# A change to a kernel

A Trainium2 kernel in raw Bass. Each change is traced through the code before it is run; then its result is given, and at the end why.

## The inputs

From the reference program:

~~~python
D_MODEL = 1024
BATCH = 1
SEQ = 512
DEPTH = 2
GRID_W = 64
CTX_LEN = 256
EPS = 1e-6
N_MOD = 6
F32 = jnp.float32
SSD_HEADS = 8
SSD_HEAD_DIM = 64
SSD_INNER = SSD_HEADS * SSD_HEAD_DIM
SSD_GROUPS = 2
SSD_STATE = 64
SSD_CONV_W = 3
SSD_CHUNK = 128
SSD_CONV_DIM = SSD_INNER + 2 * SSD_GROUPS * SSD_STATE
DIFF_HEADS = 4
DIFF_QK_DIM = 32
DIFF_V_DIM = 2 * DIFF_QK_DIM
DIFF_INNER = DIFF_HEADS * DIFF_V_DIM
MLA_HEADS = 4
MLA_Q_LORA = 192
MLA_KV_LORA = 128
MLA_NOPE = 64
MLA_ROPE = 32
MLA_V = 64
MLA_INNER = MLA_HEADS * MLA_V
MIX_WIDTH = SSD_INNER + DIFF_INNER + MLA_INNER
SSD_COLS = 2 * SSD_INNER + 2 * SSD_GROUPS * SSD_STATE + 2 * SSD_HEADS
DIFF_COLS = 3 * DIFF_HEADS * DIFF_V_DIM
MLA_COLS = MLA_Q_LORA + MLA_KV_LORA + MLA_ROPE
IN_COLS = SSD_COLS + DIFF_COLS + MLA_COLS
N_EXPERTS = 16
EC_CAPACITY = 2
EXPERT_FF = 1024
ROPE_BASE = 10000.0
Q_BLOCK = 128
kernel_name = 'hybrid_ssd_diffattn_mla_ecmoe_dit'
~~~

The reference program's inputs, by name, type and shape:

~~~text
x: float32 [1, 512, 1024]
c: float32 [1, 1024]
ctx: float32 [1, 256, 1024]
c_ctx: float32 [1024]
ada_w: float32 [2, 1024, 6144]
ada_b: float32 [2, 6144]
norm_mix_pre: float32 [2, 1024]
norm_mix_post: float32 [2, 1024]
norm_ffn_pre: float32 [2, 1024]
norm_ffn_post: float32 [2, 1024]
w_in: float32 [2, 1024, 2416]
ssd_conv_w: float32 [2, 3, 768]
ssd_conv_b: float32 [2, 768]
ssd_a_log: float32 [2, 2, 8]
ssd_dt_bias: float32 [2, 2, 8]
ssd_d: float32 [2, 8]
ssd_norm: float32 [2, 512]
diff_lam_q1: float32 [2, 32]
diff_lam_k1: float32 [2, 32]
diff_lam_q2: float32 [2, 32]
diff_lam_k2: float32 [2, 32]
diff_subln: float32 [2, 64]
mla_q_norm: float32 [2, 192]
mla_w_q_up: float32 [2, 192, 384]
mla_kv_norm: float32 [2, 128]
mla_w_kv_up: float32 [2, 128, 512]
w_out: float32 [2, 1024, 1024]
router_w: float32 [2, 1024, 16]
router_b: float32 [2, 16]
w_gate: float32 [2, 16, 1024, 1024]
w_up: float32 [2, 16, 1024, 1024]
w_down: float32 [2, 16, 1024, 1024]
~~~

## The kernel

This version passes the check below. Parts that the changes do not touch are left out, as marked.

~~~python
import itertools
import math
from contextlib import ExitStack
import numpy as np
import concourse.bass as bass
from concourse import mybir
ALU = mybir.AluOpType
ACT = mybir.ActivationFunctionType
F32 = mybir.dt.float32
U32 = mybir.dt.uint32
AX_X = mybir.AxisListType.X
AX_XY = mybir.AxisListType.XY
P = 128
D = 1024
KD = D // P
DEPTH = 2
CTX, SEQ, GRID_W = 256, 512, 64
# ... lines 18 to 21 left out
SH, SP, SG, SN = 8, 64, 2, 64
HPG = SH // SG
SI = SH * SP
CONV_T = (SI + 2 * SG * SN) // P
DH, DQ, DV = 4, 32, 64
MH, MQL, MKL, MN, MR, MV = 4, 192, 128, 64, 32, 64
MQK = MN + MR
# ... lines 29 to 34 left out
NE, FF = 16, 1024
CAP_L, CAP_C = 2 * SEQ // NE, 2 * CTX // NE
# ... lines 37 to 44 left out
SILU_AT = 6
K_ID, K_TRU, K_TRL, K_ROT, K_ONE = (i * P for i in range(5))
K_COS = 5 * P
K_SIN = K_COS + SEQ
K_EPS = K_SIN + SEQ
K_MAP = K_EPS + 1
K_TWO = K_MAP + 4
K_SEG = K_TWO + 8
K_GRP = K_SEG + 7
K_ROW = K_GRP + SG
K_SEL = K_ROW + 3
K_END = K_SEL + NE
R_ADAB, R_MPRE, R_FPRE, R_MPOST, R_FPOST = 0, 48, 56, 64, 72
R_CW, R_CB, R_QN, R_KVN, R_SN, R_SUB, R_C = 80, 98, 104, 106, 107, 111, 112
# ... lines 59 to 125 left out
    at, n = {}, 0
# ... lines 127 to 273 left out
    def filled(self, j, turn=0):
        return self.s_full[j % NSLOT], turn + (j // NSLOT + 1)
    def freed(self, j, turn=0):
        return self.s_free[j % NSLOT], turn + (j // NSLOT + 1)
    def empty(self, j, turn=0):
# ... lines 279 to 282 left out
    def next(self, sem, k=1):
        self.n[sem.name] = self.n.get(sem.name, 0) + k
        return sem, self.n[sem.name]
# ... lines 286 to 288 left out
def build(nc, T, out):
    JOB = JOBS
    with ExitStack() as ctx:
        def sb(name, cols, dt=F32):
            return ctx.enter_context(nc.sbuf_tensor(name, [P, cols], dt))
        def sem(name):
            return ctx.enter_context(nc.semaphore(name))
        ring = [sb(f"ring{i}", KD * BLK) for i in range(RING)]
        X = sb("resid", NT * D)
        K = sb("const", K_END)
# ... lines 299 to 311 left out
        small = sb("small", 488)
        dummy = sb("mark", 8)
        ssum, rstd = sb("ssum", 64), sb("rstd", 64)
# ... lines 315 to 318 left out
        A = sb("arena", arena_cols)
# ... lines 320 to 326 left out
        J = Slots(ps, [sem(f"ps_full{i}") for i in range(NSLOT)], [sem(f"ps_free{i}") for i in range(NSLOT)],
                  (s_load, 16 * N_FIRST))
        dve_step, act_step = sem("dve_step"), sem("act_step")
        dve_ph, act_ph, pool_ph = sem("dve_phase"), sem("act_phase"), sem("pool_phase")
        s_hsc, s_no = sem("context_rows_stored"), sem("row_numbers_loaded")
        S = {n: sem(n) for n in [
# ... lines 333 to 337 left out
            "cb_full", "cb_out", "seg_full_f", "seg_full_b", "seg_out_f", "seg_out_b", "z_full", "z_out", "z_ready",
            "y_full", "y_out", "rec_full", "rec_out", "gated", "dt_floor", "dt_log", "log_ready", "cb_dots", "x_ready", "coef_ready", "x_rstd", "ac_ready",
# ... lines 340 to 346 stand in the diff
        s_fzero, s_hst = sem("sum_rows_zeroed"), sem("rows_stored")
        got_lat, got_ctx = ([sem(f"got_{n}{i}") for i in range(2)] for n in ("lat", "ctx"))
        put_lat, put_ctx = sem("put_lat"), sem("put_ctx")
        def kc(c, n=P):
            return K[:, c:c + n]
        ident, ones, eps = kc(K_ID), kc(K_ONE), K[:, K_EPS:K_EPS + 1]
        def Xt(t):
            return X[:, t * D:(t + 1) * D]
        def ar(at, n):
            assert at + n <= arena_cols, (at, n)
            return A[:, at:at + n]
# ... lines 358 to 375 left out
        KH = [ar(a2 + (6 + h) * TOK, TOK) for h in range(DH)]
        QH = [X[:, h * TOK:(h + 1) * TOK] for h in range(DH)]
# ... lines 378 to 393 left out
        XB = view(xr(0, CONV_T * TOK), m=CONV_T)
# ... lines 395 to 416 left out
        rn, rn2 = ar(a1 + 10 * D, D), ar(a1 + 11 * D, D)
        htok = view(ar(0, NT * D), t=NT)
# ... lines 419 to 424 stand in the diff
        aT = [ar(b1 + i * 256, 256) for i in range(2)]
        aT_c = [ar(16704, 256), ar(15584, 256)]
        ex, idu, gv = ar(15360, 6 * NE), ar(15456, CAP_L), ar(15520, CAP_L)
        slotr = ar(15584, 6 * P)
        slots, rows, nearer_ = ar(16352, 6 * 48), ar(16640, 3 * NE), ar(16688, NE)
# ... lines 430 to 438 left out
        mod3 = mod[:, :].rearrange("p (m s) -> p m s", s=2)
        cA, cF, cGm, cGf = (coef[:, 16 * i:16 * i + 16].rearrange("p (k s) -> p k s", s=2) for i in range(4))
# ... lines 441 to 443 left out
        rows_hbm = nc.dram_tensor("normed_rows", (TOK, D), F32).ap()
# ... lines 445 to 448 left out
        y_l, got_l, xl, hT_l = ([ar(m0 + 1024 * n + i * 512, 512) for i in range(2)] for n in range(4))
        hid_l = ar(m0 + 4608, 512)
# ... lines 451 to 454 left out
        def sum_piece(px, n):
            i, p = divmod(n, 2 * (NT - CT))
            t, hf = divmod(p, 2)
            return (px[1][:, 0:512], px[2][:, 0:512], px[3][:, 512:1024])[n % 3], i, t, hf
        def expert_banks(l):
            return [J.tile(JOB[l, "lg"] + i) for i in range(NSLOT)]
# ... lines 461 to 467 stand in the diff
                      "a": ((0, 4, ar(0, 4096)),),
# ... lines 469 to 475 stand in the diff
        TURNS = [[len(earlier_blocks(l, n)) + 1 for n in range(6 * NE)] for l in range(DEPTH)]
        def expert_block(l, n):
            b, turn = HOMES[l][n], TURNS[l][n]
# ... lines 479 to 488 left out
        def small_loads(load, l, pack_to=None, rows_to=None, ups_to=None):
            pk = pack[:, l * P:(l + 1) * P]
            def rows(at, src, n):
# ... lines 492 to 530 left out
        def _(sp):
# ... lines 532 to 630 left out
            for t in range(CT, NT):
                sp.wait_ge(S["out_ready"], t - CT + 1)
                sp.dma_start(out[0, (t - CT) * P:(t - CT + 1) * P, :], Xt(t)).then_inc(s_out, 16)
            sp.wait_ge(s_out, 16 * (NT - CT))
        @block.gpsimd
        def _(pool):
# ... lines 637 to 639 left out
            pool.memset(small[:, :], 0.0).then_inc(s_zero, 1)
# ... lines 641 to 644 left out
                    pool.wait_ge(*g.next(s))
            halves_in, quarters_in = (rows_hbm.rearrange("t (a n) -> (t a) n", a=a) for a in (2, 4))
# ... lines 647 to 652 stand in the diff
                pool.indirect_dma_start(got_c[e % 2], None, quarters_in[0:4 * CTX, :], at_rows(e, NE)).then_inc(got_ctx[e % 2], 16)
            def add_context_rows(l, e):
# ... lines 655 to 669 left out
            for l in range(DEPTH):
# ... lines 671 to 720 left out
                for i, t in enumerate(q):
# ... lines 722 to 726 left out
                    if l == DEPTH - 1:
                        pool.wait_ge(S["x_ready"], 2 * (stored(l) - nq) + i + 1)
                        pool.dma_start(x_hbm[t * P:(t + 1) * P, :], Xt(t)).then_inc(s_xst, 16)
                    pool.wait_ge(S["xn_ready"], (l + 1) * NT + stored(l) - nq + i + 1)
                    pool.dma_start(rows_hbm[t * P:(t + 1) * P, :], htok[:, t - q[0], :])\
# ... lines 732 to 743 stand in the diff
                    if e >= 4 and l < DEPTH - 1:
                        add_context_rows(l, e - 4)
# ... lines 746 to 750 left out
                if l < DEPTH - 1:
                    pool.wait_ge(S["gu_lat"], NE * (l + 1))
# ... lines 753 to 767 left out
        def _(act):
# ... lines 769 to 798 left out
            def rows_out(l, part):
                j, dst = rows_job(l, part, 0), mrow[(3 * l + part) % 2][:, :]
                if j is None:
                    act.wait_ge(half_used, rows_signalled(l, part, 3))
                    act.activation(dst, J.tile(ada_job(l, part, 0))[:, 0:BLK], ACT.Copy).then_inc(S["mod_rows"], 1)
                else:
                    act.wait_ge(*J.filled(j))
                    act.activation(dst, J.tile(j)[:, 0:BLK], ACT.Copy).then_inc(*J.free(j))
            def columns_out(l, part):
                j = ada_job(l, part, 3)
                act.wait_ge(*J.filled(j))
                act.activation(mraw[:, 32 * part:32 * part + 32].rearrange("p (b c s) -> p b c s", b=4, s=2),
                               J.tile(j)[:, BLK:BLK + 32].rearrange("p (c b s) -> p b c s", c=4, s=2), ACT.Copy)\
                    .then_inc(*J.free(j))
            def residual_rstd(t0, t1):
                r = slice(56 + t0, 56 + t1)
                act.activation(rstd[:, r], ssum[:, r], ACT.Ln, bias=eps, scale=1.0 / D).then_inc(act_step, 1)
# ... lines 816 to 823 stand in the diff
                for b in range(2):
                    for c in (0, 64):
                        ins = act.activation(dsts[2 * m + b][c:c + 64, 0:CTX], src[64 * b:64 * b + 64, :], ACT.Copy, scale=scale)
                return ins
            def context_latents_out(l):
# ... lines 829 to 832 left out
                act.activation(MT[0][:, :, lc:MLA_COLS], two[:, :, lc:MLA_COLS], ACT.Copy).then_inc(*J.free(j))
# ... lines 834 to 856 left out
            for l in range(DEPTH):
# ... lines 858 to 868 left out
                for m in range(4):
                    j, scale = jb("qk") + m, DQ ** -0.5 if m < 2 else 1.0
# ... lines 871 to 913 left out
                    copy_out(PT_d[u % 2][:, 0:nk], J.tile(unit("turn", u))[:, 0:nk], unit("turn", u))
# ... lines 915 to 922 left out
                def turned_latents(i):
# ... lines 924 to 926 left out
                    for s, (dst, r0, r1, col) in enumerate(((cq0, 0, P, R_QN), (cq1, 0, MQL - P, R_QN + 1),
# ... lines 928 to 930 left out
                        ins = act.activation(dst[r0:r1, i * 256:i * 256 + 256].rearrange("p (b n) -> p b n", b=2),
                                             v4[r0:r1, :, s, :], ACT.Copy,
                                             scale=1.0 if col is None else pc[r0:r1, col:col + 1])
# ... lines 934 to 966 left out
                    copy_out(PT_m[u % 4][:, 0:nk], J.tile(pair("turn", u))[:, 0:nk], pair("turn", u))
# ... lines 968 to 992 left out
                for m in range(CONV_T):
# ... lines 994 to 996 left out
                    act.activation(XB[:, m, on], J.tile(j)[:, on], ACT.Identity, bias=pc[:, R_CB + m:R_CB + m + 1],
                                   scale=pc[:, R_CW + CONV_T + m:R_CW + CONV_T + m + 1]).then_inc(S["conv_mid"], 1)
# ... lines 999 to 1011 left out
                act.activation(CR, J.tile(jb("acT"))[:, 0:TOK], ACT.Identity, bias=K[:, K_SEG + 4:K_SEG + 5],
                               scale=K[:, K_SEG + 5:K_SEG + 6]).then_inc(*J.free(jb("acT")))
                act.wait_ge(*J.filled(jb("acT") + 1))
                act.activation(CL, J.tile(jb("acT") + 1)[:, 0:TOK], ACT.Identity, bias=K[:, K_SEG + 5:K_SEG + 6],
                               scale=K[:, K_SEG + 6:K_SEG + 7]).then_inc(*J.free(jb("acT") + 1))
# ... lines 1017 to 1024 left out
                def gate_squares(c):
# ... lines 1026 to 1031 left out
                    if completed(c, q):
                        at, n, each = norm_columns(completed(c, q))
# ... lines 1034 to 1081 left out
                act.activation(rbias[0:NE, :], J.tile(jb("rb"))[0:NE, 0:2], ACT.Copy).then_inc(*J.free(jb("rb")))
                act.wait_ge(*J.freed(jb("rb")))
                for s in range(2):
                    ins = act.activation(rdiag[0:NE, s * NE:(s + 1) * NE], K[0:NE, K_ID:K_ID + NE], ACT.Copy,
                                         scale=rbias[0:NE, s:s + 1])
                ins.then_inc(S["bias_spread"], 1)
                def tail(kind, i):
                    return tail_job(jb("tail"), nq, kind, i)
                def normed(i):
# ... lines 1091 to 1097 stand in the diff
                        .then_inc(*J.free(tail("turn", i)))
                copy_out(rrow, J.tile(jb("rb") + 1)[:, 0:2 * NE], jb("rb") + 1)
# ... lines 1100 to 1125 left out
                n0, px = l * NE, expert_banks(l)
                def hidden(e):
                    if ctx_on:
# ... lines 1129 to 1135 stand in the diff
                    act.activation(hid_l, px[0][:, 0:512], ACT.Silu).then_inc(S["silu_lat"], 1)
                def weighted(e):
                    act.wait_ge(S["down_lat"], n0 + e + 1)
                    if not ctx_on:
                        if e // 2 == LAST_PAIRS[1]:
                            act.wait_ge(S["lat_turned"], n0 + NE)
                        else:
                            act.wait_ge(S["sums_full"], 2 * (NT - CT) * (e // 2))
                        to = slice(CAP_L * (e % 2), CAP_L * (e % 2 + 1))
                        for hf in range(2):
                            r = slice(hf * CAP_L, (hf + 1) * CAP_L)
                            ins = act.activation(pair_rows[e // 2][to, hf * 512:(hf + 1) * 512], px[1][r, 512:1024], ACT.Copy,
                                                 scale=row_gate[r, e:e + 1])
                        ins.then_inc(S["y_lat"], 1)
                        return
                    if e >= 2:
                        act.wait_ge(put_lat, 16 * (n0 + e - 1))
                    act.activation(y_l[e % 2], px[1][:, 512:1024], ACT.Copy, scale=row_gate[:, e:e + 1]).then_inc(S["y_lat"], 1)
                for e in range(NE):
                    if not ctx_on and e == NE - 1:
                        weighted(e - 1)
                    hidden(e)
                    if e == NE - 1:
# ... lines 1159 to 1166 stand in the diff
                        ins = act.activation(GBf[l][0][:, hf * 512:(hf + 1) * 512], px[1 + hf][:, 0:512], ACT.Copy)
                    ins.then_inc(*J.free(jb("gf")))
# ... lines 1169 to 1222 left out
        def _(dve):
# ... lines 1224 to 1240 left out
            def rows_added(l, part, b):
                j, dst = ada_job(l, part, b), mrow[(3 * l + part) % 2][:, :]
# ... lines 1243 to 1266 left out
            for l in range(DEPTH):
# ... lines 1268 to 1589 left out
                def gate(c):
# ... lines 1591 to 1620 left out
                def tail(kind, i):
                    return tail_job(jb("tail"), nq, kind, i)
# ... lines 1623 to 1632 left out
                    dve.tensor_copy(fT[i % 2], J.tile(tail("turn", i))[:, :]).then_inc(S["ft_ready"], 1)
                def mixed_out(i):
                    j = tail("mix", i)
                    dve.wait_ge(*J.filled(j))
                    if i >= 2:
                        dve.wait_ge(*J.filled(tail("out", i - 2)))
                    TT(mixT[i % 2][:, 0:6, :], view(J.tile(j)[:, 0:6 * P], k=6),
                       fac[:, 0:6].unsqueeze(2).to_broadcast([P, 6, P]), ALU.mult).then_inc(*J.free(j))
                n0, px = l * NE, expert_banks(l)
                def modulated_rows(x, dst, src, n, parts, s, turned, done):
                    dve.wait_ge(S[turned], n0 + x + 1)
                    x4 = dst.rearrange("p (c h n) -> p c h n", h=parts, n=n)
                    TT(x4, src.rearrange("p (c h n) -> p c h n", h=parts, n=n),
                       cF[:, :, s].rearrange("p (h c) -> p c h", h=parts).unsqueeze(3)
                       .to_broadcast([P, KD // parts, parts, n]), ALU.mult).then_inc(dve_step, 1)
# ... lines 1648 to 1657 stand in the diff
                    dve.wait_ge(S["xn_ready"], (l + 1) * NT + stored(l) - nq + i + 1)
                    return dve.scalar_tensor_tensor(ex[:, c:c + NE], o[:, p:p + NE], rstd[:, 56 + t:57 + t],
                                                    rrow[:, s:s + NE], ALU.mult, ALU.add)
                def affinities(g, n, done):
# ... lines 1662 to 1665 left out
                    TT(e4, e4, top.unsqueeze(3).to_broadcast([P, 2, n, NE]), ALU.subtract).then_inc(S["shifted"], 1)
                    dve.wait_ge(*v.next(S["router_exp"]))
                    dve.tensor_reduce(tot, e4, AX_X, ALU.add).then_inc(dve_step, 1)
# ... lines 1669 to 1732 left out
                lg = J.tile(jb("lg"))
# ... lines 1734 to 1757 left out
                ins.then_inc(*J.free(jb("lg")))
                dve.wait_ge(*J.freed(jb("lg")))
                two = rows[:, 0:2 * NE].rearrange("p (a n) -> p a n", n=NE)
                dve.scalar_tensor_tensor(two, slots[:, 0:128].rearrange("p (a n) -> p a n", n=64)[:, :, 0:NE], 2.0,
                                         K[:, K_ROW:K_ROW + 2].unsqueeze(2).to_broadcast([P, 2, NE]), ALU.mult, ALU.add)
                early, late = slots[:, 144:144 + NE], slots[:, 208:208 + NE]
# ... lines 1764 to 1776 stand in the diff
                    if e >= 2:
                        dve.wait_ge(put_ctx, 16 * (n0 + e - 1))
                    dve.tensor_scalar(y_c[e % 2], px[2][:, 0:256], row_gate[:, NE + e:NE + e + 1], None,
# ... lines 1780 to 1789 stand in the diff
                        dve.wait_ge(S["sums_full"], 2 * (NT - CT) * (e - 1))
                    for i, dst in enumerate(spot_tiles[e % 2]):
                        ins = dve.tensor_scalar(dst, last_no[:, i * P:(i + 1) * P], last_rows[:, e:e + 1], None, ALU.is_equal)
                    ins.then_inc(S["spots_ready"], 1)
                def sums_added(e, p0, p1):
                    for n in range(2 * (NT - CT) * e + p0, 2 * (NT - CT) * e + p1):
                        src, _, t, hf = sum_piece(px, n)
                        dst = Fa[:, CT + t, hf * 512:(hf + 1) * 512]
                        dve.wait_ge(S["sums_full"], n + 1)
                        if e:
                            dve.wait_ge(S["sums_out"], n + 1 - 2 * (NT - CT))
                            TT(dst, dst, src, ALU.add).then_inc(S["sums_out"], 1)
# ... lines 1802 to 1814 left out
                for e in range(NE):
                    if ctx_on and e == NE - 1:
                        for s in (1, 0):
                            TT(diagf[s], ident.unsqueeze(1).to_broadcast([P, KD, P]),
                               cGf[:, :, s].unsqueeze(2).to_broadcast([P, KD, P]), ALU.mult).then_inc(S["diag_ready"], 1)
                    if ctx_on and e:
                        hidden_ctx(e)
                    if not ctx_on and e == NE - 1:
                        dve.wait_ge(S["down_lat"], n0 + NE - 1)
                        TT(last_diag, ident.unsqueeze(1).to_broadcast([P, KD, P]),
                           cGf[:, :, 0].unsqueeze(2).to_broadcast([P, KD, P]), ALU.mult).then_inc(S["diag_ready"], 1)
                    sums = not ctx_on and 3 <= e < NE - 1 and e % 2
                    if sums:
                        sums_added(e // 2 - 1, 0, 3)
# ... lines 1829 to 1837 stand in the diff
                    if e + 2 < NE:
                        modulated_lat(e + 2)
# ... lines 1840 to 1846 stand in the diff
                phase()
                def normed(t):
                    dve.wait_ge(*v.next(S["x_rstd"]))
                    dve.tensor_scalar(Fa[:, t, :], Xt(t), rstd[:, 56 + t:57 + t], None, ALU.mult).then_inc(S["xn_ready"], 1)
# ... lines 1851 to 1904 left out
        def _(pe):
# ... lines 1906 to 1938 left out
            def block_rows(l, part, b, first=None):
# ... lines 1940 to 1945 left out
                at = SILU_AT - 2 * b
# ... lines 1947 to 1955 left out
            def early_rows(l):
                for i, b in enumerate(EARLY):
                    pe.wait_ge(ring_full[i], 16 * (PRE_BLOCKS // RING + 1))
                    at = SILU_AT - 2 * b
# ... lines 1960 to 2001 left out
                pe.wait_ge(S["xn_ready"], NT + len(query_tiles(0)) + t + 1)
# ... lines 2003 to 2040 left out
            for l in range(DEPTH):
# ... lines 2042 to 2126 left out
                    turn_tile(unit("turn", u), lambda k: PD[u % 2][0][:, k * P:(k + 1) * P], n_keys(q[u % nq]) // P)
# ... lines 2128 to 2236 left out
                    turn_tile(pair("turn", u), lambda k: PM[u % 3][:, k * P:(k + 1) * P], n_keys(q[u // 2 % nq]) // P)
# ... lines 2238 to 2406 left out
                def tail(kind, i):
                    return tail_job(jb("tail"), nq, kind, i)
# ... lines 2409 to 2411 left out
                def turned(i):
                    pe.wait_ge(S["x_ready"], 2 * (stored(l) - nq) + i + 1)
                    turn_tile(tail("turn", i), lambda k: Xt(q[i])[:, k * P:(k + 1) * P])
# ... lines 2415 to 2421 left out
                        ins = mm(J.tile(tail("turn", i))[r:r + 32, 0:P], wrs[s][:, k * 32:(k + 1) * 32],
                                 fT[i % 2][:, k * P:(k + 1) * P], start=k < 4, stop=k >= 4)
# ... lines 2424 to 2476 left out
                n0, px = l * NE, expert_banks(l)
# ... lines 2478 to 2482 left out
                lg = J.tile(j)
# ... lines 2484 to 2497 left out
                def slots_turned():
                    pe.wait_ge(*w_.next(S["topk_ready"]))
                    pe.wait_ge(*w_.next(S["gates_spread"]))
                    for c in (0, 1, 3, 4):
                        ins = pe.transpose(lg[:, 640 + c * 48:640 + c * 48 + 2 * NE], slotr[0:2 * NE, c * P:(c + 1) * P],
                                           K[0:2 * NE, K_ID:K_ID + 2 * NE])
                    ins.then_inc(S["choice_turned"], 1)
                def block(n):
                    pieces, full, value = expert_block(l, n)
# ... lines 2507 to 2548 stand in the diff
                    return ins
                def sums_up(e, p0, p1):
# ... lines 2551 to 2553 left out
                    for n in range(2 * (NT - CT) * e + p0, 2 * (NT - CT) * e + p1):
                        o, i, t, hf = sum_piece(px, n)
# ... lines 2556 to 2559 left out
                def gate_up(e, n):
                    pe.wait_ge(S["lat_mod"], n0 + e + 1)
                    if e:
                        pe.wait_ge(S["silu_lat"], n0 + e)
                        pe.wait_ge(S["hid_lat"], n0 + e)
                        if ctx_on:
# ... lines 2566 to 2571 stand in the diff
                                ins = mm(px[0][hf * 64:hf * 64 + 64, col:col + 512], xl[e % 2][:, at:at + CAP_L],
                                         w[c][:, hf * 512:hf * 512 + 512], start=b + c == 0, stop=b * c == 3)
                        return ins
                    gate, up = block(n), block(n + 1)
                    ins = lat(0, gate, 0)
# ... lines 2577 to 2583 stand in the diff
                        ins = context_gate_up(e, 0, gate, up)
                    ins.then_inc(S["blocks_used"], 1)
                    if not ctx_on and 3 <= e < NE - 1 and e % 2:
                        sums_up(e // 2 - 1, 0, 3)
                    gate, up = block(n + 2), block(n + 3)
                    if both:
                        context_gate_up(e, 1, gate, up).then_inc(S["gu_ctx"], 1)
                    ins = lat(1, gate, 0)
# ... lines 2592 to 2607 stand in the diff
                    return ins
                def latent_down_ready(e):
                    pe.wait_ge(S["hidT_lat"], n0 + e + 1)
                    if e:
                        pe.wait_ge(S["y_lat"], n0 + e)
                def context_down_ready(e):
                    pe.wait_ge(S["hidT_ctx"], n0 + e + 1)
                    if e:
                        pe.wait_ge(S["y_ctx"], n0 + e)
                def down(e, n):
# ... lines 2618 to 2627 left out
                    ins.then_inc(S["blocks_used"], 1)
# ... lines 2629 to 2631 left out
                    if ctx_on and e:
                        context_down(e, 1, w).then_inc(S["down_ctx"], 1)
# ... lines 2634 to 2640 stand in the diff
                    context_down(NE - 2, 1, w[1]).then_inc(S["down_ctx"], 1)
                    latent_down_ready(NE - 2)
                    latent_down(0, w[0]).then_inc(S["blocks_used"], 1)
                    context_down_ready(NE - 1)
                    x = [block(n + 2), block(n + 3)]
# ... lines 2646 to 2659 stand in the diff
                    pe.wait_ge(S["rows_mod"], n0 + 1)
                    gate, up = block(0), block(1)
                    context_gate_up(0, 0, gate, up)
                    gate, up = block(2), block(3)
                    context_gate_up(0, 1, gate, up, range(3))
# ... lines 2665 to 2684 stand in the diff
                    for hf in range(2):
                        ins = mm(px[1 + hf][:, 0:512], ones, last_diag[:, 4 * hf:4 * hf + 4, :].rearrange("p k n -> p (k n)"),
# ... lines 2687 to 2695 left out
                for e in range(NE):
# ... lines 2697 to 2699 left out
                    if ctx_on and e == 0:
                        pe.wait_ge(S["rows_mod"], n0 + 2)
                        pe.wait_ge(S["hid_ctx"], n0 + 1)
                        n = BLOCKS[l].index((0, 1, 0))
                        context_gate_up(1, 0, block(n), block(n + 1))
                    if ctx_on and e == NE - 1:
                        last_downs()
# ... lines 2707 to 2717 stand in the diff
                        block_rows(l + 1, 0, b)
                    phase(1)
# ... lines 2720 to 2726 left out
                else:
                    down(NE - 1, BLOCKS[l].index((2, NE - 1, 0)))
                    pe.wait_ge(S["hid_lat"], n0 + NE)
                    pe.wait_ge(S["lat_mod"], n0 + NE)
# ... lines 2731 to 2753 left out
~~~

## The check

Each version is built for the chip and then run in the instruction-level simulator with its race detector on. The run must end, and the outputs must be finite and agree with the reference within bounds. A version can fail by a data race, a semaphore race, a deadlock, NaN or inf, wrong values, a read of memory that it has not written, or a refusal by the build. The simulator fills memory that was never written with NaN and refuses most reads of bytes that still belong to an earlier tile. The race detector takes semaphore waits and drains, with what follows from them, as order. Queue order serves between TensorE's matmuls and transposes, except in the row-tile case below; on another engine it does not order a compute instruction's write after an earlier compute instruction's read, whatever the distance. It also counts as data races, when nothing orders them, two engines on one PSUM bank and 32-partition quadrant, reads included; two matmuls from different row tiles of one tiling mode into one bank and quadrant; and two Pool instructions in which different Q7 cores both read or both write the same 16 partitions, the cores being counted from each operand's start partition. A wait on an engine's compute instruction covers its earlier compute instructions. Most reads of SBUF or PSUM bytes last written under another tensor's name are refused, padding included.

## Change 1, to the kernel above

~~~diff
--- before.py
+++ after.py
@@ -340,7 +340,7 @@
             "dec_exp", "w_ready", "mask_ready", "xw_ready", "g_rstd", "diag_ready", "m_rstd",
             "router_exp", "aff_ready", "bias_spread", "shifted", "logits_up", "topk_ready", "ft_ready", "routed", "wr_scaled", "top_found", "gates_spread", "spots_ready", "sums_out", "early_rows",
             "out_ready",
-            "gu_ctx", "gu_lat", "hid_turned", "hid_ctx_turned", "rows_turned", "lat_turned", "down_lat", "down_ctx", "blocks_used",
+            "gu_ctx", "gu_lat", "hid_turned", "rows_final", "rows_spread", "rows_turned", "lat_turned", "down_lat", "down_ctx", "blocks_used",
             "silu_ctx", "silu_lat", "hid_ctx", "hid_lat", "hidT_lat", "hidT_ctx", "rows_mod", "lat_mod", "y_lat", "y_ctx"]}
         extra_full = [sem(f"extra_full{i}") for i in range(EXTRA)]
         last_full = {n: sem(f"last_full_{n}") for n in LAST_HOMES if n not in range(RING)}
@@ -419,6 +419,11 @@
         Fa = view(ar(NT * D, NT * D), t=NT)
         b0 = 2 * NT * D
         b1 = b0 + NE * 96
+        def by_quarters(ap):
+            return ap.rearrange("p (k a r) -> p k a r", k=KD, r=32)
+        def token_row(l, i):
+            row = htok[:, i, :]
+            return row.rearrange("p (a k r) -> p k a r", k=KD, r=32) if l < DEPTH - 1 else row
         fT = [ar(13312 + i * D, D) for i in range(2)]
         lgT, wrs, rbias = ar(21504, TOK), [ar(22272 + i * KD * 32, KD * 32) for i in range(2)], ar(22784, 2)
         rdiag, rrow = ar(22786, 2 * NE), ar(22818, 2 * NE)
@@ -461,7 +466,7 @@
         extra_homes = [((0, 4, extra[i]),) for i in range(EXTRA)]
         m1 = m0 + 5120
         got_c, xc, hT_c, y_c = ([ar(m1 + 512 * n + i * 256, 256) for i in range(2)] for n in (0, 1, 4, 5))
-        sg_c, hid_c = (ar(m1 + 1024 + i * 512, 512) for i in range(2))
+        sg_c, hid_c = (ar(m1 + 1024 + i * 512, 256) for i in range(2))
         last_homes = {"dead": ((0, 1, wqu[:, 0:1024]), (1, 2, wkv[:, 0:1024]), (2, 3, kc(K_COS, 1024)), (3, 4, mrows[:, :])),
                       "wide": ((0, 2, X[:, 0:2048]), (2, 4, ar(4096, 2048))),
                       "x": ((0, 4, X[:, CT * D:NT * D]),),
@@ -469,7 +474,13 @@
                       "b": ((0, 2, ar(6144, 2048)), (2, 4, ar(m1, 2048))),
                       "d": ((0, 3, ar(m1 + 2048, 3072)), (3, 4, ar(m0 + 3584, 1024)))}
         zero = A[:, arena_cols - 256:arena_cols]
-        row_no, row_gate = small[:, 0:32].bitcast(U32), small[:, 32:64]
+        row_no, row_gate, row_quarter = small[:, 0:32].bitcast(U32), small[:, 32:64], small[:, 64:96].bitcast(U32)
+        def in_chunks(ap, n):
+            return ap.rearrange("p (k n) -> p k n", n=n)
+        def turned_blocks(ap, n):
+            return ap.rearrange("p (k h t) -> p h k t", h=n, t=32)
+        def block_rows_of(ap, n):
+            return ap.rearrange("p (h k r) -> p h k r", h=n, r=32)
         BLOCKS = [expert_blocks(l)[0] for l in range(DEPTH)]
         LET_GO = [expert_blocks(l)[1] for l in range(DEPTH)]
         HOMES = [block_homes(l) for l in range(DEPTH)]
@@ -647,6 +658,10 @@
             halves_sum, quarters_sum = ([s.rearrange("t (a n) -> (t a) n", a=a) for s in sum_hbm] for a in (2, 4))
             def at_rows(e, c):
                 return bass.IndirectOffsetOnAxis(ap=row_no[:, c + e:c + e + 1], axis=0)
+            def gather_quarters(e):
+                for h in range(2):
+                    at = bass.IndirectOffsetOnAxis(ap=row_quarter[:, h * NE + e:h * NE + e + 1], axis=0)
+                    pool.indirect_dma_start(got_l[e % 2][:, h * 256:(h + 1) * 256], None, quarters_in, at).then_inc(got_lat[e % 2], 16)
             def gather_lat(e):
                 pool.indirect_dma_start(got_l[e % 2], None, halves_in, at_rows(e, 0)).then_inc(got_lat[e % 2], 16)
             def gather_ctx(e):
@@ -732,12 +747,13 @@
                         .then_inc(s_hst if t >= CT else s_hsc, 16)
                 phase()
                 pool.wait_ge(s_hst, 16 * (NT - CT) * (l + 1))
-                gather_lat(0)
-                gather_lat(1)
+                gather = gather_quarters if l < DEPTH - 1 else gather_lat
+                gather(0)
+                gather(1)
                 for e in range(2, NE + 3):
                     if e < NE:
                         pool.wait_ge(S["lat_turned"], l * NE + e - 1)
-                        gather_lat(e)
+                        gather(e)
                         if l < DEPTH - 1:
                             pool.wait_ge(S["rows_turned"], l * NE + e - 1)
                             gather_ctx(e)
@@ -816,8 +832,8 @@
                 act.wait_ge(*a.next(act_step))
                 act.activation(rstd[:, r], rstd[:, r], ACT.Exp, scale=-0.5).then_inc(act_step, 1)
                 act.wait_ge(*a.next(act_step))
-            def norm_tile(dst, t):
-                act.activation(dst, Xt(t), ACT.Copy, scale=rstd[:, 56 + t:57 + t]).then_inc(S["xn_ready"], 1)
+            def norm_tile(dst, t, src=None):
+                act.activation(dst, Xt(t) if src is None else src, ACT.Copy, scale=rstd[:, 56 + t:57 + t]).then_inc(S["xn_ready"], 1)
             def modulate(dst, src, k, s):
                 return act.activation(dst, src, ACT.Identity, bias=mod3[:, k, s:s + 1], scale=cA[:, k, s:s + 1])
             def context_heads_out(dsts, m, src, scale):
@@ -1091,7 +1107,10 @@
                     act.wait_ge(*a.next(S["x_ready"]))
                     square(q[i], rn)
                     residual_rstd(q[i], q[i] + 1)
-                    norm_tile(htok[:, i, :], q[i])
+                    if ctx_on:
+                        norm_tile(token_row(l, i), q[i], by_quarters(Xt(q[i])))
+                    else:
+                        norm_tile(token_row(l, i), q[i])
                 def logits_out(i):
                     act.wait_ge(S["routed"], stored(l) - nq + i + 1)
                     act.activation(lgT[:, q[i] * P:(q[i] + 1) * P], J.tile(tail("turn", i))[:, 0:P], ACT.Copy)\
@@ -1129,7 +1148,7 @@
                         act.wait_ge(S["gu_ctx"], n0 + e + 1)
                         if e:
                             act.wait_ge(S["hid_ctx"], n0 + e)
-                        act.activation(sg_c[64:P, :], px[1][0:64, 0:512], ACT.Silu).then_inc(S["silu_ctx"], 1)
+                        act.activation(sg_c, px[1][:, 0:256], ACT.Silu).then_inc(S["silu_ctx"], 1)
                     act.wait_ge(S["gu_lat"], n0 + e + 1)
                     if e:
                         act.wait_ge(S["hid_lat"], n0 + e)
@@ -1159,8 +1178,9 @@
                         log_exp_table()
                     if e and (ctx_on or e < NE - 1):
                         weighted(e - 1)
-                    act.wait_ge(S["hid_turned"], n0 + e + 1)
-                    act.activation(hT_l[0], px[2][:, 512:1024], ACT.Copy).then_inc(S["hidT_lat"], 1)
+                    if not ctx_on:
+                        act.wait_ge(S["hid_turned"], e + 1)
+                        act.activation(hT_l[0], px[2][:, 512:1024], ACT.Copy).then_inc(S["hidT_lat"], 1)
                 if not ctx_on:
                     act.wait_ge(*J.filled(jb("gf")))
                     for hf in range(2):
@@ -1648,10 +1668,22 @@
                     dve.wait_ge(*v.next(dve_step))
                     TT(x4, x4, mod3[:, 24:32, s].rearrange("p (h c) -> p c h", h=parts).unsqueeze(3)
                        .to_broadcast([P, KD // parts, parts, n]), ALU.add).then_inc(S[done], 1)
+                def turned_rows(dst, src, h, s, turned, done):
+                    dve.transpose(turned_blocks(dst, h), block_rows_of(src, h)).then_inc(S[turned], 1)
+                    x3, n = in_chunks(dst, 32 * h), 32 * h
+                    dve.wait_ge(*v.next(S[turned]))
+                    TT(x3, x3, cF[:, :, s].unsqueeze(2).to_broadcast([P, KD, n]), ALU.mult).then_inc(dve_step, 1)
+                    dve.wait_ge(*v.next(dve_step))
+                    TT(x3, x3, mod3[:, 24:32, s].unsqueeze(2).to_broadcast([P, KD, n]), ALU.add).then_inc(S[done], 1)
                 def modulated_lat(x):
-                    modulated_rows(x, xl[x % 2], px[3][:, 0:512], CAP_L, 2, 0, "lat_turned", "lat_mod")
+                    if not ctx_on:
+                        modulated_rows(x, xl[x % 2], px[3][:, 0:512], CAP_L, 2, 0, "lat_turned", "lat_mod")
+                        return
+                    dve.wait_ge(got_lat[x % 2], 32 * (x // 2 + 1))
+                    turned_rows(xl[x % 2], got_l[x % 2], 2, 0, "lat_turned", "lat_mod")
                 def modulated_ctx(x):
-                    modulated_rows(x, xc[x % 2], px[3][:, 512:768], CAP_C, 4, 1, "rows_turned", "rows_mod")
+                    dve.wait_ge(got_ctx[x % 2], 16 * (x // 2 + 1))
+                    turned_rows(xc[x % 2], got_c[x % 2], 1, 1, "rows_turned", "rows_mod")
                 idi = idu.bitcast(U32)
                 def scaled_logits(i, o, p):
                     t, c, s = q[i], expert_column(q[i]), NE if q[i] < CT else 0
@@ -1764,13 +1796,21 @@
                 TT(row_gate[:, 0:NE], early, late, ALU.max)
                 TT(nearer_, early, late, ALU.is_ge).then_inc(dve_step, 1)
                 dve.wait_ge(*v.next(dve_step))
-                dve.copy_predicated(rows[:, NE:2 * NE], nearer_.bitcast(U32), rows[:, 0:NE]).then_inc(dve_step, 1)
-                dve.wait_ge(*v.next(dve_step))
-                if not ctx_on:
+                dve.copy_predicated(rows[:, NE:2 * NE], nearer_.bitcast(U32), rows[:, 0:NE]).then_inc(S["rows_final"], 1)
+                dve.wait_ge(S["rows_final"], l + 1)
+                if ctx_on:
+                    dve.tensor_copy(row_no[:, 0:NE], rows[:, NE:2 * NE])
+                    dve.wait_ge(S["rows_spread"], 1)
+                    dve.scalar_tensor_tensor(slots[:, 240:272], lg[:, 0:2 * NE], 2.0,
+                                             K[:, K_ROW + 2:K_ROW + 3].to_broadcast([P, 2 * NE]), ALU.mult, ALU.add)\
+                        .then_inc(dve_step, 1)
+                    dve.wait_ge(*v.next(dve_step))
+                    dve.tensor_copy(row_quarter, slots[:, 240:272])
+                else:
                     for i in range(2):
                         r = slice(i * CAP_L, (i + 1) * CAP_L)
                         dve.tensor_copy(last_rows[r, :], rows[r, NE:2 * NE].rearrange("p (a b) -> p a b", b=2)[:, :, i])
-                dve.tensor_copy(row_no[:, 0:NE], rows[:, NE:2 * NE])
+                    dve.tensor_copy(row_no[:, 0:NE], rows[:, NE:2 * NE])
                 phase()
                 def weighted(e):
                     dve.wait_ge(S["down_ctx"], n0 + e + 1)
@@ -1780,10 +1820,17 @@
                                       ALU.mult).then_inc(S["y_ctx"], 1)
                 def hidden_ctx(e):
                     dve.wait_ge(S["silu_ctx"], n0 + e + 1)
-                    TT(hid_c[64:P, :], sg_c[64:P, :], px[1][64:P, 0:512], ALU.mult).then_inc(S["hid_ctx"], 1)
+                    TT(hid_c, sg_c, px[1][:, 256:512], ALU.mult).then_inc(S["hid_ctx"], 1)
                 def hidden_ctx_out(e):
-                    dve.wait_ge(S["hid_ctx_turned"], n0 + e + 1)
-                    dve.tensor_copy(hT_c[e % 2], px[3][:, 768:1024]).then_inc(S["hidT_ctx"], 1)
+                    dve.wait_ge(S["hid_ctx"], n0 + e + 1)
+                    if e >= 2:
+                        dve.wait_ge(S["down_ctx"], n0 + e - 1)
+                    dve.transpose(in_chunks(hT_c[e % 2], 32), in_chunks(hid_c, 32)).then_inc(S["hidT_ctx"], 1)
+                def hidden_lat_out(e):
+                    dve.wait_ge(S["hid_lat"], n0 + e + 1)
+                    if e:
+                        dve.wait_ge(S["down_lat"], n0 + e)
+                    dve.transpose(turned_blocks(hT_l[0], 2), block_rows_of(hid_l, 2)).then_inc(S["hidT_lat"], 1)
                 def spots(e):
                     dve.wait_ge(s_no, 16)
                     if e >= 2:
@@ -1829,9 +1876,11 @@
                     dve.wait_ge(S["silu_lat"], n0 + e + 1)
                     TT(hid_l, hid_l, px[0][:, 512:1024], ALU.mult).then_inc(S["hid_lat"], 1)
                     if ctx_on and e:
-                        if 2 <= e < NE - 1:
+                        hidden_ctx_out(e)
+                        if e >= 2:
                             weighted(e - 1)
-                        hidden_ctx_out(e)
+                    if ctx_on:
+                        hidden_lat_out(e)
                     if sums:
                         sums_added(e // 2 - 1, 3, 8)
                         spots(e // 2 + 1)
@@ -1840,7 +1889,6 @@
                         if ctx_on:
                             modulated_ctx(e + 2)
                 if ctx_on:
-                    weighted(NE - 2)
                     weighted(NE - 1)
                     dve.wait_ge(s_late, 16 * N_LATE)
                     parameters(l + 1)
@@ -2507,42 +2555,23 @@
                     pe.wait_ge(full, value)
                     return [buf[:, k * D:(k + 1) * D] for k0, k1, buf in pieces for k in range(k1 - k0)]
                 def latent_rows_turned(x):
-                    pe.wait_ge(got_lat[x % 2], 16 * ((n0 + x) // 2 + 1))
+                    pe.wait_ge(got_lat[x % 2], 16 * (n0 + x // 2 + 1))
                     if x:
                         pe.wait_ge(S["lat_mod"], n0 + x)
                     for c in range(4):
                         ins = pe.transpose(px[3][:, c * P:(c + 1) * P], got_l[x % 2][:, c * P:(c + 1) * P], ident)
                     ins.then_inc(S["lat_turned"], 1)
-                def context_rows_turned(x):
-                    pe.wait_ge(got_ctx[x % 2], 16 * ((n0 + x) // 2 + 1))
-                    if x:
-                        pe.wait_ge(S["rows_mod"], n0 + x)
-                        pe.wait_ge(S["hidT_ctx"], n0 + max(x - 1, 1))
-                    for c in range(2):
-                        ins = pe.transpose(px[3][:, 512 + c * P:512 + (c + 1) * P], got_c[x % 2][:, c * P:(c + 1) * P],
-                                           ident)
-                    ins.then_inc(S["rows_turned"], 1)
-                def rows_turned(x):
-                    latent_rows_turned(x)
-                    if ctx_on:
-                        context_rows_turned(x)
                 def context_gate_up(e, b, gate, up, cs=range(4)):
                     for c in cs:
-                        at = (c % 2) * P + (2 * b + c // 2) * CAP_C
-                        for i, (w, hf) in enumerate(((gate, 0), (gate, 1), (up, 0), (up, 1))):
-                            ins = mm(px[1][32 * i:32 * i + 32, 0:512], xc[e % 2][:, at:at + CAP_C],
-                                     w[c][:, hf * 512:hf * 512 + 512], start=b + c == 0, stop=b * c == 3)
+                        at = (4 * b + c) * CAP_C
+                        for w, col in ((gate, 0), (up, 256)):
+                            for a in range(4):
+                                ins = mm(px[1][32 * a:32 * a + 32, col:col + 256], xc[e % 2][:, at:at + CAP_C],
+                                         by_quarters(w[c])[:, :, a, :], start=b + c + col == 0, stop=b * c == 3 and col > 0)
                     return ins
-                def context_hidden_turned(e):
-                    pe.wait_ge(S["hid_ctx"], n0 + e + 1)
-                    pe.wait_ge(S["rows_mod"], n0 + (min(e + 2, NE) if e else 1))
-                    for c in range(4):
-                        ins = pe.transpose(px[3][:, 768 + c * 64:832 + c * 64], hid_c[64:P, c * P:(c + 1) * P],
-                                           K[64:P, K_ID + 64:K_ID + P])
-                    ins.then_inc(S["hid_ctx_turned"], 1)
                 def context_down(e, b, w):
                     for c in range(4):
-                        at = c * 64 + b * CAP_C
+                        at = (4 * b + c) * CAP_C
                         for i in range(4):
                             ins = mm(px[2][32 * i:32 * i + 32, 0:256], hT_c[e % 2][:, at:at + CAP_C],
                                      w[c][:, i * 256:(i + 1) * 256], start=b + c == 0, stop=b * c == 3)
@@ -2566,6 +2595,14 @@
                             pe.wait_ge(S["hid_ctx"], n0 + e)
                     both = ctx_on and e > 0
                     def lat(b, w, col):
+                        if ctx_on:
+                            for c in range(4):
+                                at = (4 * b + c) * CAP_L
+                                for h, a in itertools.product(range(2), range(4)):
+                                    ins = mm(px[0][32 * a:32 * a + 32, col + 256 * h:col + 256 * h + 256],
+                                             xl[e % 2][:, at + 32 * h:at + 32 * h + 32], by_quarters(w[c])[:, :, a, :],
+                                             start=b + c + h == 0, stop=b * c * h == 3)
+                            return ins
                         for c in range(4):
                             at = c * P + b * CAP_L
                             for hf in range(2):
@@ -2577,7 +2614,7 @@
                     if e == 0:
                         ins.then_inc(S["gate_used"], 1)
                     ins = lat(0, up, 512)
-                    if e == 0:
+                    if e == 0 and not ctx_on:
                         latent_rows_turned(1)
                     if both and e > 1:
                         pe.wait_ge(S["rows_mod"], n0 + e + 1)
@@ -2592,16 +2629,14 @@
                     if e == 0 and gates_alone(l) > 1:
                         ins.then_inc(S["gate_used"], 1)
                     lat(1, up, 512).then_inc(S["gu_lat"], 1)
-                def hidden_turned(e, with_context=True):
-                    if ctx_on and e and with_context:
-                        context_hidden_turned(e)
+                def hidden_turned(e):
                     pe.wait_ge(S["hid_lat"], n0 + e + 1)
                     for c in range(4):
                         ins = pe.transpose(px[2][:, 512 + c * P:512 + (c + 1) * P], hid_l[:, c * P:(c + 1) * P], ident)
                     ins.then_inc(S["hid_turned"], 1)
                 def latent_down(b, w):
                     for c in range(4):
-                        at = c * P + b * CAP_L
+                        at = (4 * b + c) * CAP_L if ctx_on else c * P + b * CAP_L
                         for hf in range(2):
                             ins = mm(px[1][hf * 64:hf * 64 + 64, 512:1024], hT_l[0][:, at:at + CAP_L],
                                      w[c][:, hf * 512:hf * 512 + 512], start=b + c == 0, stop=b * c == 3)
@@ -2634,7 +2669,6 @@
                     latent_down(1, w).then_inc(S["down_lat"], 1)
                 def last_downs():
                     n = BLOCKS[l].index((2, NE - 2, 0))
-                    context_hidden_turned(NE - 1)
                     context_down_ready(NE - 2)
                     w = [block(n), block(n + 1)]
                     context_down(NE - 2, 0, w[0])
@@ -2646,14 +2680,11 @@
                     context_down(NE - 1, 0, x[0])
                     context_down(NE - 1, 1, x[1]).then_inc(S["down_ctx"], 1)
                     latent_down(1, w[1]).then_inc(S["down_lat"], 1)
-                    hidden_turned(NE - 1, with_context=False)
                     gate_rows(last_gate_job(l, 1), diagf[1])
                     parameters_turned(l + 1)
                     latent_down_ready(NE - 1)
                     latent_down(0, x[0]).then_inc(S["blocks_used"], 1)
                     latent_down(1, x[1]).then_inc(S["down_lat"], 1)
-                if ctx_on:
-                    context_rows_turned(0)
                 busy_meanwhile(2 if ctx_on else 4)
                 affinities_turned()
                 if ctx_on:
@@ -2665,20 +2696,23 @@
                     busy_meanwhile(6)
                     slots_turned()
                     context_gate_up(0, 1, gate, up, range(3, 4)).then_inc(S["gu_ctx"], 1)
+                    pe.wait_ge(S["rows_final"], l + 1)
+                    for h, a in itertools.product(range(2), range(4)):
+                        ins = mm(lg[32 * a:32 * a + 32, h * NE:(h + 1) * NE], K[:, K_ID + 32 * h:K_ID + 32 * h + 32],
+                                 rows[:, NE:2 * NE], start=True, stop=True)
+                    ins.then_inc(S["rows_spread"], 1)
                 else:
                     busy_meanwhile(23)
                     slots_turned()
                 phase(1)
                 busy_meanwhile(6 if ctx_on else 16)
                 if ctx_on:
-                    context_hidden_turned(0)
                     pe.wait_ge(S["hidT_ctx"], n0 + 1)
-                    pe.wait_ge(*J.freed(tail("turn", nq - 2)))
-                    context_rows_turned(1)
                     for b in range(2):
                         ins = context_down(0, b, block(4 + b))
                     ins.then_inc(S["down_ctx"], 1)
-                latent_rows_turned(0)
+                if not ctx_on:
+                    latent_rows_turned(0)
                 def last_gate_rows():
                     pe.wait_ge(*w_.next(S["diag_ready"]))
                     pe.wait_ge(S["sums_out"], 2 * (NT - CT) * LAST_PAIRS[0])
@@ -2707,11 +2741,12 @@
                         continue
                     if e and not (ctx_on and e == 1) and (ctx_on or e < NE - 1):
                         down(e - 1, BLOCKS[l].index((2, e - 1, 0)))
-                    hidden_turned(e)
+                    if not ctx_on:
+                        hidden_turned(e)
                     if e == (0 if ctx_on else NE - 2):
                         down(e, BLOCKS[l].index((2, e, 0)))
-                    if e + 2 < NE:
-                        rows_turned(e + 2)
+                    if not ctx_on and e + 2 < NE:
+                        latent_rows_turned(e + 2)
                 if ctx_on:
                     pe.wait_ge(S["y_ctx"], n0 + NE)
                     for b in range(EARLY[0]):
~~~

### Trace

1. The hunks in order. Layer 0 is the layer with context on, and layer 1 is the layer without it.
 - Semaphores: `hid_ctx_turned` goes; `rows_final` and `rows_spread` come.
 - Views `by_quarters`, `token_row`; `sg_c` and `hid_c` become [128,256].
 - `row_quarter` = `small[:, 64:96]`; chunk and block views.
 - Pool: `gather_quarters`, two DMAs per expert on `got_lat[e % 2]`; layer 1 keeps `gather_lat`.
 - ACT: `norm_tile` writes permuted rows; context Silu reads `px[1][:, 0:256]`; the `hid_turned` copy stays only in layer 1.
 - DVE: `turned_rows`, `hidden_ctx_out` and `hidden_lat_out` transpose in SBUF; `row_quarter` is built from `lg[:, 0:32]`; `weighted(14)` moves into the loop.
 - PE: layer-0 transposes go; gate/up matmuls write 32-row quarters; down indices become `(4b+c)*CAP`; a matmul spreads `rows`.

2. Permutation. `token_row` puts feature k*128+32a+r at a*256+k*32+r, so quarter a of a token holds 8 runs of 32. `got_c[32a+t, 32k+r]` is transposed blockwise to `xc[32a+r, 32k+t]`, which is feature k*128+p of token t. `context_gate_up` reads `at = (4*b+c)*32`. The latent form gives `xl[p, 64k+32h+t]`, read at `(4*b+c)*64 + 32h`. Both agree. The Trainium skill's page on VectorE says its transpose works on 32×32 blocks only, which is the form used here. Whether the builder accepts the three free dims is not shown by a printed line.

3. Row indices. `lg[32a+i, 16h+e]` becomes `rows[32h+i, 16+e]`, the half-0 index 2*row, since partitions 0 to 63 hold half 0. Doubling and adding `K_ROW + 2` gives 4*row plus the quarter, provided that constant is the quarter number; its fill is left out. `slots[:, 240:272]` fits in 288 columns, and the wait on `rows_final` covers earlier DVE reads. Other users of `small[:, 64:96]` are in left-out lines.

4. Gather counts. Layer 0 adds 32 per expert, 8 experts per semaphore: 256. Layer 1 waits `16 * (n0 + x // 2 + 1)` with n0=16, so 272 for x=0. That agrees. Gather e+2 is issued only after the transpose of expert e, which itself waited for the full count. Closed.

5. PSUM flags. In `context_gate_up` the first matmul at c=0, col=0 starts each quadrant a; col=256 has start False and finds cleared bits, so it overwrites. `lat` does the same with h=0 then h=1 in each bank. All tiles use 128 rows, so only column tiles differ. Gate and up in `px[1]` bank 0 are read by ACT, then by DVE after `silu_ctx`, and PE rewrites after `hid_ctx`. Closed.

6. Overwriting `xl[e % 2]` by `modulated_lat(e+2)`: DVE has waited `silu_lat` n0+e+1, which follows `gu_lat` of e, which covers PE's reads. `xc` is covered through `silu_ctx`. `hT_l[0]` is rewritten after `down_lat` n0+e, and `hT_c` after `down_ctx` n0+e-1. Closed.

7. Deadlock at the end of layer 0. PE runs `gate_up(15)`, then context down 14 (`down_ctx` 15), which lets DVE's `weighted(14)` pass and raise `y_ctx` to 15. `context_down_ready(15)` needs that and `hidT_ctx` 16, raised before it. `hidden_lat_out(15)` waits `down_lat` 15, which PE then raises. There is no cycle. The `rows_final` and `rows_spread` pair goes DVE to PE to DVE, with both before `phase`. No cycle there either.

8. Is `hid_l` still protected against ACT's next write? The reader used to be PE: `hidden_turned(e)` transposed `hid_l` ahead of `gate_up(e+1)` in the PE queue, so `gu_lat` of e+1 covered the read. In layer 0 the reader is now DVE: `dve.transpose(turned_blocks(hT_l[0], 2), block_rows_of(hid_l, 2)).then_inc(S["hidT_lat"], 1)`. The writer is `act.activation(hid_l, px[0][:, 0:512], ACT.Silu)`, behind `gu_ctx`, `hid_ctx`, `gu_lat` n0+e+1 and `hid_lat` n0+e.

9. Trip e=1. PE runs `down(0)` before `gate_up(1)`, and `latent_down_ready(0)` waits `hidT_lat` 1. ACT's write for expert 1 is thus ordered after the transpose of expert 0.

10. Trip e=2. No down follows `gate_up(1)`: the condition `not (ctx_on and e == 1)` skips it. PE proceeds to `gate_up(2)`, waiting `lat_mod` 3, `silu_lat` 2, `hid_lat` 2, `hid_ctx` 2 and `rows_mod` 3.
 - `hid_lat` 2 is raised by the DVE multiply that precedes `hidden_ctx_out(1)` and `hidden_lat_out(1)`.
 - `lat_mod` 3 and `rows_mod` 3 come from DVE's trip 0.
 - None of these is a DVE instruction at or after the transpose of expert 1.
 - `hidT_lat` 2 is awaited only in `down(1)`, queued after `gate_up(2)` has raised `gu_lat` 3.
 - ACT's other wait so far is `weighted(0)` on `down_lat` 1, and hidT_lat 2 is not needed for it.
 So ACT may write Silu of expert 2 into `hid_l` while DVE has yet to transpose expert 1.

11. Middle trip e=8. `gu_lat` 9 needs `hid_lat` 8 and `lat_mod` 9, raised in DVE's trip 6; ACT has `down_lat` 7 from `weighted(6)`. The transpose of expert 7 raises `hidT_lat` 8, awaited in `down(7)`, after `gate_up(8)`. Same gap. At e=15, `last_downs` likewise follows `gate_up(15)`. The weight-block waits concern load buffers; the SP lines behind them are left out, and no printed wait there names `hidT_lat`.

12. A second place: `hid_c`. DVE writes it in `hidden_ctx(e)` and reads it in `hidden_ctx_out(e)`. For most trips a later own wait, `v.next(S["lat_turned"])` in `modulated_lat(e+2)`, covers the read. In trip 14 no modulation follows. `weighted(13)` waits `down_ctx` 14, and `hidden_lat_out(14)` waits `hid_lat` 15, whose multiply came before the read. In trip 15 `hidden_ctx(15)` waits only `silu_ctx` 16, which rests on `gate_up(15)` and `hid_ctx` 15. The write after the earlier read on DVE has no covering wait, and the check does not take DVE queue order for that.

13. Weighing. Layout, counts and the deadlock paths close. The missing order on `hid_l` recurs on every layer-0 trip from e=2, and it is met before the `hid_c` gap at e=15. The values may well come out right in time, since `gate_up` is long, but for these two instructions the detector takes only waits and drains, with what follows from them, as order. The forecast is a data race on `hid_l` between DVE's transpose and ACT's Silu. The remaining doubt is an unseen wait in the left-out lines.

Verdict before the run: it fails with a data race (chance of passing: 7 in 100).

### Result

The version failed with a data race.

~~~text
RaceCondition: Single-core race (core 0)
WRITE(arena) without proper synchronization with prior op READ(arena) which is DVE instruction #577, but this WRITE is only synchronized with DVE instructions through #575.
Prior Instruction I-4350 : DVE StreamTranspose wait:S[down_lat]>=1 out=[dt.float32@arena_set+15360:[[22912, 128], [32, 2], [64, 8], [1, 32]]] in=[dt.float32@arena_set+16896:[[22912, 128], [1, 512]]]  update:S[hidT_lat]++1
Current Instruction I-2077 : ACT Activation wait:S[hid_lat]>=2 out=[dt.float32@arena_set+16896:[[22912, 128], [1, 512]]] in=[dt.float32@ps3_set:[[1024, 128], [1, 512]], 0, 1, 0] func=ActivationFunctionType.Silu  update:S[silu_lat]++1
~~~

## Trying a fix

Step 10 found it: DVE #577, I-4350 with `down_lat` 1, is `hidden_lat_out(1)`; I-2077 with `hid_lat` 2 is ACT's `hidden(2)`, covered only through #575. ACT must await `hidT_lat` in layer 0. Step 12's `hid_c` gap gets a `hidT_ctx` wait.

~~~diff
--- before.py
+++ after.py
@@ -1152,5 +1152,5 @@
                     act.wait_ge(S["gu_lat"], n0 + e + 1)
                     if e:
-                        act.wait_ge(S["hid_lat"], n0 + e)
+                        act.wait_ge(S["hidT_lat" if ctx_on else "hid_lat"], n0 + e)
                     act.activation(hid_l, px[0][:, 0:512], ACT.Silu).then_inc(S["silu_lat"], 1)
                 def weighted(e):
@@ -1821,4 +1821,6 @@
                 def hidden_ctx(e):
                     dve.wait_ge(S["silu_ctx"], n0 + e + 1)
+                    if e:
+                        dve.wait_ge(S["hidT_ctx"], n0 + e)
                     TT(hid_c, sg_c, px[1][:, 256:512], ALU.mult).then_inc(S["hid_ctx"], 1)
                 def hidden_ctx_out(e):
~~~

`hidT_lat` e follows the multiply and the transpose of expert e-1, so both uses of `hid_l` are covered. That transpose needs `down_lat` e-1, from `down(e-2)`, queued before `gate_up(e)`, so no cycle appears. `hidT_ctx` e is already raised in DVE's own queue. The remaining risk is a hidden second fault: the unprinted users of `small[:, 64:96]`, or the `J.freed` wait that the change removed. Chance of passing: 77 in 100.

The patched version passed the check.

The pass confirms that the two waits together are enough for the check; the patched version was not run on a chip. The `hidT_lat` wait cures the `hid_l` fault, since it awaits the read itself. It keeps the whole change. The `hidT_ctx` hunk closes the gap of step 12, which no run reported or tested alone.

## Why change 1 failed

The rule that decides is the check's: a write on one engine after a read on another needs an order made by semaphore waits or drains, and a wait for a count that was raised before the read gives none. In the kernel before, PE's `hidden_turned(e)` read `hid_l` ahead of `gate_up(e + 1)`, so `gu_lat` covered the read.

The Trainium skill's overview calls unsynchronised concurrent access a real hazard, so a chip is exposed too. Whether the data is corrupted there is a matter of timing (not run).

The trace in hindsight. Steps 8 to 10 decided it, and they hold. Recounts hold too: 272 in step 4, and `hidT_lat` 8 awaited in `down(7)` after `gate_up(8)` in step 11. Step 11 places `hid_lat` 8 and `lat_mod` 9 together in DVE's trip 6; only `lat_mod` 9 is raised there. `hid_lat` 8 is raised in trip 7, by the multiply ahead of the transpose of expert 7, so the gap stands. The result settles the doubt in step 13 about an unseen wait. Step 12's `hid_c` gap was not reported; the patched version closes it with the `hidT_ctx` wait, and no run isolates it. Step 3 rested on the left-out fill of `K_ROW + 2`, and the patched version's pass bears its values out within the bounds. Step 2 left the transpose's free dims open, and the message shows that instruction built.

To carry over. When a buffer's reader moves to another engine, recheck the next writer's waits: a semaphore that covered the old reader through its queue may be raised without the new read having finished.
